# A change to a kernel

A Trainium2 kernel in Tile for eight cores. Each change is traced through the code before it is run; then its result is given, and at the end why.

## The inputs

From the reference program:

~~~python
D_MODEL = 2048
BATCH = 1
SEQ = 256
DEPTH = 2
PLE_DIM = 256
D_FF = 4 * D_MODEL
EPS = 1e-6
SB_HEADS = 8
SB_HEAD_DIM = D_MODEL // (2 * SB_HEADS)
SB_BLOCK = 128
SB_W = SB_HEADS * SB_HEAD_DIM
GLA_HEADS = 8
GLA_DV = D_MODEL // (2 * GLA_HEADS)
GLA_DK = GLA_DV // 2
GLA_GATE_RANK = 16
GLA_TAU = 16.0
GLA_CHUNK = 64
GLA_K = GLA_HEADS * GLA_DK
GLA_V = GLA_HEADS * GLA_DV
AB_SPLITS = [SB_W, 2 * SB_W, 3 * SB_W, 3 * SB_W + GLA_K, 3 * SB_W + 2 * GLA_K,
             3 * SB_W + 2 * GLA_K + GLA_V, 3 * SB_W + 2 * GLA_K + GLA_V + GLA_GATE_RANK]
AB_IN = 3 * SB_W + 2 * GLA_K + 2 * GLA_V + GLA_GATE_RANK
AB_OUT = SB_W + GLA_V
SSD_INNER = 2 * D_MODEL
SSD_HEAD_DIM = 64
SSD_HEADS = SSD_INNER // SSD_HEAD_DIM
SSD_GROUPS = 8
SSD_STATE = 128
SSD_CONV = 4
SSD_CHUNK = 128
SSD_BC = SSD_GROUPS * SSD_STATE
SSD_CONV_DIM = SSD_INNER + 2 * SSD_BC
SSD_IN = SSD_INNER + SSD_CONV_DIM + SSD_HEADS
kernel_name = "hybrid_stickbreak_gla_ssd_block"
F32 = jnp.float32
~~~

The reference program's inputs, by name, type and shape, before any split over the cores:

~~~text
x: bfloat16 [1, 256, 2048]
p: bfloat16 [2, 1, 256, 256]
norm_mix: bfloat16 [2, 2048]
norm_mlp: bfloat16 [2, 2048]
ab_w_in: bfloat16 [1, 2048, 6160]
ab_w_gate_up: bfloat16 [1, 16, 512]
ab_b_gate: bfloat16 [1, 512]
ab_gla_norm: bfloat16 [1, 128]
ab_w_out: bfloat16 [1, 2048, 2048]
ssd_w_in: bfloat16 [1, 2048, 10304]
ssd_conv_w: bfloat16 [1, 4, 6144]
ssd_conv_b: bfloat16 [1, 6144]
ssd_dt_bias: bfloat16 [1, 64]
ssd_a_log: bfloat16 [1, 64]
ssd_d: bfloat16 [1, 64]
ssd_norm: bfloat16 [1, 4096]
ssd_w_out: bfloat16 [1, 4096, 2048]
mlp_w_up: bfloat16 [2, 2048, 8192]
mlp_w_down: bfloat16 [2, 8192, 2048]
ple_w_proj: bfloat16 [2, 256, 2048]
ple_w_gate: bfloat16 [2, 2048, 2048]
final_norm: bfloat16 [2048]
~~~

## The kernel

This version passes the check below. Parts that the changes do not touch are left out, as marked.

~~~python
from contextlib import ExitStack
import concourse.bass as bass
from concourse import mybir
BF = mybir.dt.bfloat16
F32 = mybir.dt.float32
AF = mybir.ActivationFunctionType
OP = mybir.AluOpType
AX = mybir.AxisListType
C8 = ("core_a", "core_b", "hbm")
GROUPS = [list(range(8))]
D = 2048
EPS = 1e-6
def input_shard_spec():
    return {
        "norm_mlp": (None, C8),
        "ab_w_gate_up": (None, None, C8),
        "ab_b_gate": (None, C8),
        "ab_w_out": (None, None, C8),
        "ssd_dt_bias": (None, C8),
# ... lines 20 to 28 stand in the diff
    }
def kernel(tc, ins, outs):
    nc = tc.nc
    V, S, P, T = nc.vector, nc.scalar, nc.gpsimd, nc.tensor
    out = outs[0]
    es = ExitStack()
    with es:
        cp = es.enter_context(tc.tile_pool(name="const", bufs=1))
        wp = es.enter_context(tc.tile_pool(name="wts", bufs=1))
        ap = es.enter_context(tc.tile_pool(name="act", bufs=2))
        ph1 = ExitStack()
        a1 = ph1.enter_context(tc.tile_pool(name="ph1", bufs=2))
        pp = es.enter_context(tc.tile_pool(name="psum", bufs=8, space=bass.MemoryType.PSUM))
        def psum(shape, dt=F32):
            return pp.tile(shape, dt, name="ps", tag="ps")
        def bc(ap_, shape):
            return ap_.to_broadcast(shape)
        def rcv_tile(w=256):
            big_ = ap.tile([128, 8 * 258], BF, name="rcv", tag="rcv", bufs=4)
            return big_[:, 0:8 * w].rearrange("p (r f) -> p r f", r=8)
# ... lines 49 to 51 left out
        def wdma(out_ap, in_ap, depth=4):
            i = nc.sync.dma_start(out=out_ap, in_=in_ap)
            if gate_on[0] is not None:
                tc.add_manual_dep(i.ins, gate_on[0].ins.name,
                                  mybir.DependencyInfo(mybir.DependencyClass.Sync, mybir.DependencyReason.DATA),
                                  reason="weights behind the exchanges")
                gate_on[0] = None
            if len(chain) >= depth:
                tc.add_manual_dep(i.ins, chain[-depth].ins.name,
                                  mybir.DependencyInfo(mybir.DependencyClass.Sync, mybir.DependencyReason.DATA),
                                  reason="pace weight loads")
            chain.append(i)
            return i
        gate_on = [None]
        def rowsrc(a):
            return a.rearrange("(k p) c -> p k c", p=128)
        def sdma(out_ap, in_ap):
            nc.sync.dma_start(out=out_ap, in_=in_ap)
        def load_blk(shape, tag, src, kstep, cstep, bufs=None, name=None, depth=4, depth2=None):
            w = wp.tile(shape, BF, name=name or tag, tag=tag, bufs=bufs)
            for c in range(0, shape[2], cstep):
                for k in range(0, shape[1], kstep):
                    wdma(w[:, k:k + kstep, c:c + cstep], src[:, k:k + kstep, c:c + cstep],
                         depth2 if depth2 and 2 * c >= shape[2] else depth)
            return w
        def xload(t):
# ... lines 78 to 84 stand in the diff
        sdma(g0r[16:17, :], ins["ab_gla_norm"][:, :])
        xs.append(xload(1))
        pid = nc.sync.partition_id()
        win = wp.tile([128, 16, 784], BF, name="win", tag="W1")
        wsrc = ins["ab_w_in"][0].rearrange("(k p) c -> p k c", p=128)
        GQ, GK, GV, GL, SQ, SK, GO, SV = 0, 64, 128, 256, 272, 400, 528, 656
        wdma(win[:, :, GL:GL + 16], wsrc[:, :, 5120:5136], 3)
        wdma(win[:, :, GK:GK + 64], wsrc[:, :, bass.ds(pid * 64 + 3584, 64)], 3)
        wdma(win[:, :, GV:GV + 128], wsrc[:, :, bass.ds(pid * 128 + 4096, 128)], 3)
        wgu = cp.tile([32, 64], BF, name="wgu")
        sdma(wgu[0:16, :], ins["ab_w_gate_up"][0])
        sdma(wgu[16:17, :], ins["ab_b_gate"][:, :])
        wdma(win[:, :, GQ:GQ + 64], wsrc[:, :, bass.ds(pid * 64 + 3072, 64)], 3)
        wdma(win[:, :, SQ:SQ + 128], wsrc[:, :, bass.ds(pid * 128, 128)], 3)
        xo = []
        for t in range(2):
            xo_t = a1.tile([128, 256], BF, name="xo_t")
            sdma(xo_t[:], ins["x"][0, t * 128:(t + 1) * 128, bass.ds(pid * 256, 256)])
            xo.append(xo_t)
        wdma(win[:, :, SK:SK + 128], wsrc[:, :, bass.ds(pid * 128 + 1024, 128)], 3)
        prm = cp.tile([64, 128], BF, name="prm")
        V.memset(prm[:], 0.0)
        sdma(prm[16:20, :], ins["norm_mlp"].rearrange("l (j p) -> (l j) p", p=128))
        sdma(prm[20:22, :], ins["norm_mix"][1, bass.ds(pid * 256, 256)].rearrange("(j p) -> j p", p=128))
        wdma(win[:, :, GO:GO + 128], wsrc[:, :, bass.ds(pid * 128 + 5136, 128)], 3)
        sdma(prm[23:27, :], ins["ssd_norm"][0].rearrange("(j p) -> j p", p=128))
        cw = ins["ssd_conv_w"][0]
        for k in range(2):
            sdma(prm[27 + k * 6:31 + k * 6, :], cw[k, bass.ds(pid * 512, 512)].rearrange("(j p) -> j p", p=128))
        wdma(win[:, :, SV:SV + 128], wsrc[:, :, bass.ds(pid * 128 + 2048, 128)], 3)
        for k in range(2, 4):
# ... lines 116 to 122 stand in the diff
        cbv = ins["ssd_conv_b"][0]
        sdma(prm[51:55, :], cbv[bass.ds(pid * 512, 512)].rearrange("(j p) -> j p", p=128))
        sdma(prm[55:56, :], cbv[bass.ds(pid * 128 + 4096, 128)].rearrange("(j p) -> j p", p=128))
# ... lines 126 to 132 stand in the diff
        sdma(wproj[:], ins["ple_w_proj"].rearrange("l (k p) c -> p l k c", p=128))
        up = [None, None]
        dn = [None, None]
        wg = [None, None]
        up[0] = load_blk([128, 16, 1024], "up", rowsrc(ins["mlp_w_up"][0]), 4, 256, depth2=2)
        rows_b = cp.tile([128, 24], BF, name="rows_b")
        sdma(rows_b[:, 0:8], ins["ssd_dt_bias"][0].partition_broadcast(128))
        sdma(rows_b[:, 8:16], ins["ssd_a_log"][0].partition_broadcast(128))
# ... lines 141 to 148 stand in the diff
        identf = cp.tile([128, 128], F32, name="identf")
        P.memset(identf[:], 0.0)
        aff(identf[:], [[-1, 128]], OP.not_equal, 1.0, 0, 1)
        identb = cp.tile([128, 128], BF, name="identb")
        V.tensor_copy(identb[:], identf[:])
        onesf = cp.tile([128, 128], F32, name="onesf")
        V.memset(onesf[:], 1.0)
        onesb = cp.tile([128, 128], BF, name="onesb")
        V.memset(onesb[:], 1.0)
        neghalf = cp.tile([128, 1], F32, name="neghalf")
        V.memset(neghalf[:], -0.5)
        ge_rc = cp.tile([128, 128], F32, name="ge_rc")
        P.memset(ge_rc[:], 1.0)
        aff(ge_rc[:], [[-1, 128]], OP.is_ge, 0.0, 0, 1)
        le_rc = cp.tile([128, 128], F32, name="le_rc")
        P.memset(le_rc[:], 1.0)
# ... lines 165 to 169 left out
        V.memset(sgn[0:64, :], 1.0)
        V.memset(sgn[64:128, :], -1.0)
        qsc = cp.tile([128, 1], F32, name="qsc")
        V.memset(qsc[0:64, :], 0.125)
        V.memset(qsc[64:128, :], 1.0)
        ga = a1.tile([32, 256], BF, name="ga", bufs=1)
        V.memset(ga[:], 1.0)
        ke = a1.tile([128, 3, 64], BF, name="ke", bufs=1)
        V.memset(ke[:], 0.0)
        g0T = cp.tile([128, 32], F32, name="g0T")
        pps = psum([128, 32], BF)
        T.transpose(pps[:, 0:17], g0r[0:17, :], identb[0:17, 0:17])
        V.tensor_copy(g0T[:, 0:17], pps[:, 0:17])
        xT = a1.tile([128, 16, 256], BF, name="xT", bufs=1)
        h = [None, None]
        r0, sss = [], []
# ... lines 186 to 192 stand in the diff
                ps = psum([128, 4, 128], BF)
                for k in range(4):
                    kk = q * 4 + k
                    T.transpose(ps[:, k, :], xs[t][:, kk * 128:(kk + 1) * 128], identb[:])
                if q != 3:
                    V.tensor_tensor(out=xT[:, q * 4:(q + 1) * 4, t * 128:(t + 1) * 128], in0=ps[:],
                                    in1=bc(g0T[:, q * 4:(q + 1) * 4].unsqueeze(2), [128, 4, 128]), op=OP.mult)
                else:
                    for k in range(4):
                        S.activation(xT[:, 12 + k, t * 128:(t + 1) * 128], ps[:, k, :], AF.Copy, scale=g0T[:, 12 + k:13 + k])
        for t in range(2):
            ss = sss[t]
            V.tensor_scalar(out=ss[:], in0=ss[:], scalar1=1.0 / D, scalar2=EPS, op0=OP.mult, op1=OP.add)
            r_ = ap.tile([128, 1], F32, name="r0")
            P.tensor_tensor(out=r_[:], in0=ss[:], in1=neghalf[:], op=OP.pow)
            r0.append(r_)
        big = cp.tile([128, 128], BF, name="big")
        V.tensor_scalar(out=big[:], in0=ge_rc[:], scalar1=1e30, scalar2=None, op0=OP.mult)
        nbig = cp.tile([128, 128], BF, name="nbig")
        V.tensor_scalar(out=nbig[:], in0=ge_rc[:], scalar1=-1e30, scalar2=None, op0=OP.mult)
        lebd = cp.tile([128, 128], F32, name="lebd")
        V.tensor_copy(lebd[:], le_rc[:])
        V.memset(lebd[0:64, 64:128], 0.0)
        gtbd = cp.tile([128, 128], F32, name="gtbd")
        V.tensor_copy(gtbd[:], gt_rc[:])
        V.memset(gtbd[64:128, 0:64], 0.0)
        cumT = cp.tile([128, 128], F32, name="cumT")
        V.tensor_scalar(out=cumT[:], in0=lebd[:], scalar1=-1.0 / 16, scalar2=None, op0=OP.mult)
        sfxT = cp.tile([128, 128], F32, name="sfxT")
        V.tensor_scalar(out=sfxT[:], in0=gtbd[:], scalar1=-1.0 / 16, scalar2=None, op0=OP.mult)
        le8 = cp.tile([128, 128], F32, name="le8")
        V.tensor_scalar(out=le8[:], in0=le_rc[:], scalar1=0.125, scalar2=None, op0=OP.mult)
        turn = {}
        def lane(key, n):
# ... lines 227 to 237 stand in the diff
            dst = ap.tile([128, 8, 1], F32, name="statg", bufs=4)
            with tc.collective(replica_groups=GROUPS, shared_outs=[dst[:]], sems=1, stream=lane(f"s{t}", 2)) as cc:
                inc = cc.remote_dma_broadcast_einops(dst[:], src[:], remote_sem=cc.sems[0], repeat="R p f -> S p R f")
                cc.wait_inc(cc.sems[0], inc, acquire=[dst[:]])
            return dst
        h1_mark = [None]
        def tok_stat(src):
            sq = ap.tile([128, 2, 128], BF, name="sqh", bufs=1)
            h1_mark[0] = S.activation(sq[:], src[:], AF.Square)
            ps = psum([128, 1])
            for j in range(2):
                T.matmul(ps[:], lhsT=sq[:, j, :], rhs=onesb[:, 0:1], start=(j == 0), stop=(j == 1))
            st = ap.tile([128, 1], F32, name="st", bufs=4)
            V.tensor_copy(st[:], ps[:])
            return st
        def rstd_tok(statg, n, power):
            s = ap.tile([128, 1], F32, name="rs_s", bufs=4)
            V.tensor_reduce(out=s[:], in_=statg[:, :, 0], axis=AX.X, op=OP.add)
            V.tensor_scalar(out=s[:], in0=s[:], scalar1=1.0 / n, scalar2=EPS, op0=OP.mult, op1=OP.add)
# ... lines 257 to 262 left out
        def spread(r):
            return spread_mm(spread_dg(r))
# ... lines 265 to 268 left out
        def spread_mm(dg):
            ps = psum([128, 128])
            T.matmul(ps[:], lhsT=onesf[:], rhs=dg[:], start=True, stop=True)
            rb = ap.tile([128, 128], F32, name="rb", bufs=3)
            S.copy(rb[:], ps[:])
            return rb
# ... lines 275 to 288 left out
        for t in range(2):
# ... lines 290 to 294 left out
            vg.append(v_)
            pst_.append(ps)
        psx = psum([128, 2, 128], BF)
        for t in range(2):
            T.transpose(psx[0:16, t, :], gl_s[:, t, :], identb[:])
# ... lines 300 to 310 left out
        V.tensor_scalar(out=mm[:], in0=psg[:], scalar1=-40.0, scalar2=None, op0=OP.max)
# ... lines 312 to 317 left out
        S.copy(rb0[:], psr[:].rearrange("p t f -> p (t f)"))
# ... lines 319 to 328 left out
        V.scalar_tensor_tensor(out=sqT[:], in0=psSQ[:], scalar=sc, in1=rb0[:], op0=OP.mult, op1=OP.mult)
        V.tensor_scalar(out=nsqT[:], in0=sqT[:], scalar1=-1.0, scalar2=None, op0=OP.mult)
# ... lines 331 to 335 left out
        V.scalar_tensor_tensor(out=egr[:], in0=egq[:], scalar=qsc[:], in1=rb0[:], op0=OP.mult, op1=OP.mult)
# ... lines 337 to 339 left out
        V.tensor_tensor(out=qd[:], in0=psq[0:64, :], in1=egr[0:64, :], op=OP.mult)
        ki = a1.tile([64, 256], BF, name="g_ki", bufs=1)
        V.tensor_tensor(out=ki[:], in0=psq[64:128, :], in1=egr[64:128, :], op=OP.mult)
# ... lines 343 to 346 left out
        V.tensor_tensor(out=skT[:], in0=psSK[:], in1=rb0[:], op=OP.mult)
        QK = [(0, 0), (1, 0), (1, 1)]
        zp = psum([128, 3, 128])
        for i, (q, b) in enumerate(QK):
            T.matmul(zp[:, i, :], lhsT=skT[:, tks[b]], rhs=sqT[:, tks[q]], start=True, stop=(b != q))
            if b == q:
                T.matmul(zp[:, i, :], lhsT=identb[:], rhs=nbig[:], start=False, stop=True)
        sp = a1.tile([128, 3, 128], F32, name="s_sp", bufs=1)
        V.tensor_scalar(out=sp[:], in0=zp[:], scalar1=40.0, scalar2=None, op0=OP.min)
# ... lines 356 to 364 left out
        V.tensor_tensor(out=scT[:], in0=scp[:], in1=bc(lebd[:].unsqueeze(1), V2), op=OP.mult)
        st_b = a1.tile([64, 3, 128], BF, name="g_stb", bufs=1)
        V.tensor_tensor(out=sp[:], in0=zp[:], in1=sp[:], op=OP.max)
        state = None
        for c in range(3):
# ... lines 370 to 372 left out
            else:
                V.scalar_tensor_tensor(out=ns[:], in0=state[:], scalar=egq[0:64, c * 64 + 63:c * 64 + 64],
                                       in1=dst_[0:64, c, :], op0=OP.mult, op1=OP.add)
            S.copy(st_b[:, c, :], ns[:])
# ... lines 377 to 386 left out
        S.activation(sq[:], og[:], AF.Square)
        cps = psum([128, 3, 128])
        for i, (q, b) in enumerate(QK):
            T.matmul(cps[:, i, :], lhsT=skT[:, tks[b]], rhs=nsqT[:, tks[q]], start=True, stop=False)
            if b == q:
                T.matmul(cps[:, i, :], lhsT=identb[:], rhs=big[:], start=False, stop=False)
# ... lines 393 to 398 left out
        V.tensor_scalar(out=rr[:], in0=rrp[:], scalar1=1.0 / 128, scalar2=EPS, op0=OP.mult, op1=OP.add)
# ... lines 400 to 402 left out
        V.tensor_tensor(out=ogn[:], in0=og[:], in1=rr[:], op=OP.mult)
# ... lines 404 to 406 left out
        V.tensor_tensor(out=gg[:], in0=psGO[:], in1=rb0[:], op=OP.mult)
        m1 = a1.tile([128, 256], F32, name="go_m", bufs=1)
        V.tensor_scalar(out=m1[:], in0=gg[:], scalar1=-40.0, scalar2=None, op0=OP.max)
# ... lines 410 to 414 left out
        for t in range(2):
# ... lines 416 to 419 left out
            sv.append(v_)
        V.scalar_tensor_tensor(out=m1[:], in0=gg[:], scalar=g0T[:, 16:17], in1=m1[:], op0=OP.mult, op1=OP.mult)
        pays = []
        for t in range(2):
            pay = ap.tile([128, 258], BF, name="pay", tag="pay", bufs=4)[:, 0:256]
            V.tensor_tensor(out=pay[:, 128:256], in0=ogn[:, tks[t]], in1=m1[:, tks[t]], op=OP.mult)
            pays.append(pay)
        ops = psum([128, 2, 128])
        for t in range(2):
            bl = [i for i, (q, b) in enumerate(QK) if q == t]
            for i in bl:
                T.matmul(ops[:, t, :], lhsT=sv[QK[i][1]][:], rhs=w_[:, i, :], start=(i == bl[0]), stop=(i == bl[-1]))
        for t in range(2):
            V.tensor_copy(pays[t][:, 0:128], ops[:, t, :])
            og_ = rcv_tile()
            gather(t, og_, pays[t])
            hg.append(og_)
# ... lines 437 to 439 left out
        T.transpose(pps[:], prm[:], identb[0:64, 0:64])
        V.tensor_copy(prmT[:], pps[:])
        for t in range(2):
            ps = psum([128, 2, 128], BF)
            for j in range(2):
                T.transpose(ps[:, j, :], xo[t][:, j * 128:(j + 1) * 128], identb[:])
            h[t] = ap.tile([128, 2, 128], F32, name="h", tag="h", bufs=4)
            S.copy(h[t][:], ps[:])
# ... lines 448 to 451 left out
        for l in range(2):
            ps = psum([128, 2, 256], BF)
            for t in range(2):
                for k in range(2):
                    T.transpose(ps[:, k, tks[t]], ptok[:, l, t, k * 128:(k + 1) * 128], identb[:])
            pT = a1.tile([128, 2, 256], BF, name="pT")
            S.copy(pT[:], ps[:])
            pTs.append(pT)
# ... lines 460 to 475 left out
        def send(t, pay):
            rc = rcv_tile()
            gather(t, rc, pay)
            rcv[t] = rc
        def new_pay():
            return ap.tile([128, 258], BF, name="pay", tag="pay", bufs=4)[:, 0:256]
        def jf(x):
            return x.rearrange("p (j f) -> p j f", j=2)
        def send_stat(t):
            stg[t] = gather_stat(t, tok_stat(h[t]))
        rcv = [None, None]
        stg = [None, None]
        for t in range(2):
            ps = psum([128, 2, 128])
            for m in range(2):
                for k in range(16):
                    T.matmul(ps[:, m, :], lhsT=wout[:, k, m * 128:(m + 1) * 128],
                             rhs=hg[t][:, k % 8, (k // 8) * 128:(k // 8 + 1) * 128], start=(k == 0), stop=(k == 15))
            pay = new_pay()
            for j in range(2):
                V.scalar_tensor_tensor(out=pay[:, j * 128:(j + 1) * 128], in0=ps[:, j, :], scalar=prmT[:, 16 + j:17 + j],
                                       in1=hgm[t][:, j, :], op0=OP.mult, op1=OP.add)
            send(t, pay)
            hn = ap.tile([128, 2, 128], F32, name="h", tag="h", bufs=4)
            V.tensor_tensor(out=hn[:], in0=ps[:], in1=h[t][:], op=OP.add)
            h[t] = hn
        for t in range(2):
            send_stat(t)
        ph1.close()
        a2 = es.enter_context(tc.tile_pool(name="ph2", bufs=1, reuse_waits="tile"))
        ssi = wp.tile([128, 16, 776], BF, name="ssi", tag="W1")
        ssrc = ins["ssd_w_in"][0].rearrange("(k p) c -> p k c", p=128)
        XC, BC_, CC, DT = 0, 512, 640, 768
        wdma(ssi[:, :, DT:DT + 8], ssrc[:, :, bass.ds(pid * 8 + 10240, 8)])
        for q in range(8):
            ks = slice(q * 2, q * 2 + 2)
            wdma(ssi[:, ks, XC:XC + 512], ssrc[:, ks, bass.ds(pid * 512 + 4096, 512)])
        for c0, s0 in ((BC_, 8192), (CC, 9216)):
            for k in range(0, 16, 4):
# ... lines 515 to 539 stand in the diff
            a = act[t]
            for b in banks:
                ps = psum([128, 4, 128])
                for m in range(4):
                    mm_ = b * 4 + m
                    if m == 2 and between is not None:
                        between()
                    for k in range(16):
                        T.matmul(ps[:, m, :], lhsT=up[l][:, k, mm_ * 128:(mm_ + 1) * 128],
                                 rhs=rcv[t][:, k // 2, (k % 2) * 128:(k % 2 + 1) * 128], start=(k == 0), stop=(k == 15))
# ... lines 550 to 589 stand in the diff
                hgm[t] = ap.tile([128, 2, 128], F32, name="hgm")
                for j in range(2):
                    V.tensor_scalar(out=hgm[t][:, j, :], in0=hq_[:, j, :], scalar1=prmT[:, 20 + j:21 + j], scalar2=None,
                                    op0=OP.mult)
            else:
                pst = psum([128, 2, 128])
                for j in range(2):
                    T.transpose(pst[:, j, :], hq_[:, j, :], identf[:])
                hqt = ap.tile([128, 256], F32, name="hqt", tag="h", bufs=4)
                V.tensor_tensor(out=hqt[:], in0=pst[:].rearrange("p j f -> p (j f)"), in1=hppt[:, t, :], op=OP.add)
                hq[t] = hqt
        gate_mark = [None]
        def ple_gate(t):
            ps = psum([128, 2, 128])
            for m in range(2):
                for k in range(16):
                    T.matmul(ps[:, m, :], lhsT=wg[0][:, k, m * 128:(m + 1) * 128],
                             rhs=rcv[t][:, k // 2, (k % 2) * 128:(k % 2 + 1) * 128], start=(k == 0), stop=(k == 15))
            th = ap.tile([128, 2, 128], F32, name="th", tag="thrg", bufs=1)
            gate_mark[0] = S.activation(th[:], ps[:], AF.Tanh, scale=0.5)
            pay = new_pay()
            tg = ap.tile([128, 2, 128], F32, name="tg", bufs=1)
            V.tensor_tensor(out=tg[:], in0=th[:], in1=hppg[:, :, tks[t]], op=OP.mult)
            V.tensor_tensor(out=jf(pay[:]), in0=tg[:], in1=hgm[t][:], op=OP.add)
            send(t, pay)
            V.tensor_tensor(out=th[:], in0=th[:], in1=hpp[:, :, tks[t]], op=OP.mult)
            hn = ap.tile([128, 2, 128], F32, name="h", tag="h", bufs=4)
            V.tensor_tensor(out=hn[:], in0=th[:], in1=hq[t][:], op=OP.add)
            h[t] = hn
        mlp_up_r2(0, 0)
        rowf = cp.tile([128, 24], F32, name="rowf")
        V.tensor_copy(rowf[:], rows_b[:])
        a_neg = cp.tile([128, 8], F32, name="a_neg")
        S.activation(a_neg[:], rowf[:, 8:16], AF.Exp)
        V.tensor_scalar(out=a_neg[:], in0=a_neg[:], scalar1=-1.0, scalar2=None, op0=OP.mult)
        dhalf = cp.tile([128, 8], F32, name="dhalf")
        V.tensor_scalar(out=dhalf[:], in0=rowf[:, 16:24], scalar1=0.5, scalar2=None, op0=OP.mult)
        diag = a2.tile([128, 30, 128], BF, name="diag")
# ... lines 628 to 640 stand in the diff
        pss_ = [None]
        def fm(t, c0, ps_ap):
            for k in range(16):
                T.matmul(ps_ap, lhsT=ssi[:, k, c0:c0 + 128],
                         rhs=rcv[t][:, k // 2, (k % 2) * 128:(k % 2 + 1) * 128], start=(k == 0), stop=(k == 15))
        def tm(t, rhs, ps_ap):
            for k in range(16):
                T.matmul(ps_ap, lhsT=rcv[t][:, k // 2, (k % 2) * 128:(k % 2 + 1) * 128],
                         rhs=rhs(k), start=(k == 0), stop=(k == 15))
        in_ps = [None, None]
        lws = [None, None]
        def in_x(t):
            psd = psum([128, 512])
            tm(t, lambda k: ssi[:, k, DT:DT + 8], psd[:, 0:8])
            ps = psum([128, 4, 128])
            for i in range(4):
                fm(t, XC + i * 128, ps[:, i, :])
            r = rstd_tok(stg[t], D, -0.5)
# ... lines 659 to 661 left out
        def in_x2(t):
            psd, ps, dg = in_ps[t]
            r = rst[t]
            rb = spread_mm(dg)
# ... lines 666 to 669 left out
            V.tensor_tensor(out=xc[:, 0:4, 3:131], in0=ps[:], in1=bc(rb[:].unsqueeze(1), [128, 4, 128]), op=OP.mult)
            xcs[t] = xc
            dx = a2.tile([128, 8], F32, name="dx", bufs=2)
            V.scalar_tensor_tensor(out=dx[:], in0=psd[:, 0:8], scalar=r[:], in1=rowf[:, 0:8], op0=OP.mult, op1=OP.add)
# ... lines 674 to 683 left out
        def in_dt2(t):
# ... lines 685 to 687 left out
            V.tensor_scalar(out=w1[:], in0=u[:], scalar1=1.0, scalar2=-1.0, op0=OP.add, op1=OP.add)
            eq = a2.tile([128, 8], F32, name="d_eq", bufs=1)
            V.tensor_scalar(out=eq[:], in0=w1[:], scalar1=0.0, scalar2=None, op0=OP.is_equal)
            V.tensor_tensor(out=w1[:], in0=w1[:], in1=eq[:], op=OP.add)
# ... lines 692 to 696 left out
            V.tensor_tensor(out=lw[:], in0=lw[:], in1=eq[:], op=OP.add)
            dt_ = a2.tile([128, 8], F32, name="d_dt", bufs=2)
            V.scalar_tensor_tensor(out=dt_[:], in0=dx[:], scalar=0.0, in1=lw[:], op0=OP.max, op1=OP.add)
# ... lines 700 to 703 left out
        def in_bc(t, between=None):
# ... lines 705 to 710 left out
            V.tensor_tensor(out=xc[:, 4:6, 3:131], in0=ps[:], in1=bc(rb[:].unsqueeze(1), [128, 2, 128]), op=OP.mult)
# ... lines 712 to 714 left out
        def in_z(t):
            psz = psum([128, 512])
            tm(t, lambda k: wz[k // 8][:, k % 8, :], psz[:])
            pszs[t] = psz
        def in_z_ev(t):
# ... lines 720 to 725 left out
            V.scalar_tensor_tensor(out=zs[:], in0=zt[:], scalar=1.0, in1=psz[:], op0=OP.add, op1=OP.mult)
            zss[t] = zs
            rhs_[t] = rh
        def conv(t):
            xc = xcs[t]
            xs2 = a2.tile([128, 6, 128], BF, name="xs2", bufs=2)
            for i0, n in ((4, 2), (0, 4)):
                ps = psum([128, 4, 128])
                for i in range(n):
                    for k in range(4):
                        T.matmul(ps[:, i, :], lhsT=diag[:, k * 6 + i0 + i, :], rhs=xc[:, i0 + i, k:k + 128],
                                 start=(k == 0), stop=False)
                    T.matmul(ps[:, i, :], lhsT=diag[:, 24 + i0 + i, :], rhs=onesb[:], start=False, stop=True)
                tn = a2.tile([128, 4, 128], F32, name="c_tn", tag="f2k", bufs=2)
                S.activation(tn[:, 0:n, :], ps[:, 0:n, :], AF.Tanh, scale=0.5)
                V.scalar_tensor_tensor(out=xs2[:, i0:i0 + n, :], in0=tn[:, 0:n, :], scalar=1.0, in1=ps[:, 0:n, :],
                                       op0=OP.add, op1=OP.mult)
            xs2s[t] = xs2
        ees, cbs = [None, None], [None, None]
        dms = [None, None]
        def seg_dm(t):
            da = das[t]
            dms[t] = []
            for b in range(2):
                dm = a2.tile([128, 4, 128], F32, name="dm", tag="f2k", bufs=2)
                V.tensor_tensor(out=dm[:], in0=bc(gt_rc[:].unsqueeze(1), [128, 4, 128]),
                                in1=bc(da[:, b * 4:b * 4 + 4].unsqueeze(2), [128, 4, 128]), op=OP.mult)
                dms[t].append(dm)
# ... lines 754 to 763 left out
        def ssd_cb(t):
# ... lines 765 to 769 left out
            for i in range(4):
                T.transpose(pst[:, i, :], xs2[:, i, :], identb[:])
            xtk = a2.tile([128, 8, 64], BF, name="xtk", bufs=1)
            S.copy(xtk[:].rearrange("p h e -> p (h e)"), pst[:].rearrange("p i f -> p (i f)"))
# ... lines 774 to 776 left out
        def ssd_cb_ev(t):
# ... lines 778 to 782 left out
            V.tensor_tensor(out=ee[:], in0=ee[:], in1=bc(cbm[:].unsqueeze(1), [128, 8, 128]), op=OP.mult)
            xdt = a2.tile([128, 8, 64], BF, name="xdt", bufs=1)
            V.tensor_tensor(out=xdt[:], in0=xtk[:], in1=bc(dts[t][:].unsqueeze(2), [128, 8, 64]), op=OP.mult)
            yd = a2.tile([128, 8, 64], BF, name="yd", bufs=1)
            V.tensor_tensor(out=yd[:], in0=xtk[:], in1=bc(dhalf[:].unsqueeze(2), [128, 8, 64]), op=OP.mult)
            yos = []
            if t == 1:
# ... lines 790 to 792 left out
                V.tensor_tensor(out=yo[:], in0=pso[:], in1=bc(dec[:].unsqueeze(2), [128, 8, 64]), op=OP.mult)
                ydo = a2.tile([128, 8, 64], BF, name="ydo", tag="xtk", bufs=1)
                V.tensor_tensor(out=ydo[:], in0=yd[:], in1=yo[:], op=OP.add)
                yd = ydo
            else:
                xdd = a2.tile([128, 8, 64], BF, name="xdd", tag="xdd", bufs=1)
                V.tensor_tensor(out=xdd[:], in0=xdt[:], in1=bc(dec[:].unsqueeze(2), [128, 8, 64]), op=OP.mult)
                pss_[0] = xdd
            cbs[t] = (xdt, yd)
        def ssd_ym(t):
            xdt, yd = cbs[t]
            ee = ees[t]
            psy = psum([128, 8, 64])
            for hh in range(8):
                T.matmul(psy[:, hh, :], lhsT=ee[:, hh, :], rhs=xdt[:, hh, :], start=True, stop=False)
                T.matmul(psy[:, hh, :], lhsT=identb[:], rhs=yd[:, hh, :], start=False, stop=True)
            y2 = a2.tile([128, 512], BF, name="y2", bufs=1)
            V.scalar_tensor_tensor(out=y2[:], in0=psy[:].rearrange("p h e -> p (h e)"), scalar=rhs_[t][:], in1=zss[t][:],
                                   op0=OP.mult, op1=OP.mult)
            y2s[t] = y2
        def ssd_yf(t):
            y2 = y2s[t]
            psT = psum([128, 4, 128], BF)
            for i in range(4):
                T.transpose(psT[:, i, :], y2[:, i * 128:(i + 1) * 128], identb[:])
# ... lines 818 to 823 stand in the diff
            stg[t] = gather_stat(t, sy)
        def ssd_state():
            psb = psum([128, 128], BF)
            T.transpose(psb[:], xs2s[0][:, 4, :], identb[:])
            btk = a2.tile([128, 128], BF, name="btk", bufs=1)
            S.copy(btk[:], psb[:])
            pss = psum([128, 512])
            T.matmul(pss[:], lhsT=btk[:], rhs=pss_[0][:].rearrange("p h e -> p (h e)"), start=True, stop=True)
            prev = a2.tile([128, 512], BF, name="prev", tag="xdd", bufs=1)
# ... lines 833 to 855 stand in the diff
        def ssd_pre2(t):
            rb = spread_mm(pdg[t])
            rb_m[t] = rb
            rg = ap.tile([128, 2, 128], F32, name="rg", tag="thrg", bufs=1)
            hgm[t] = ap.tile([128, 2, 128], F32, name="hgm")
            for j in range(2):
                g = prmT[:, 18 + j:19 + j]
                V.tensor_scalar(out=rg[:, j, :], in0=rb[:], scalar1=g, scalar2=None, op0=OP.mult)
                V.tensor_scalar(out=hgm[t][:, j, :], in0=h[t][:, j, :], scalar1=g, scalar2=None, op0=OP.mult)
# ... lines 865 to 873 stand in the diff
            V.tensor_tensor(out=jf(pay[:]), in0=tg[:], in1=hgm[t][:], op=OP.add)
            send(t, pay)
            hn = ap.tile([128, 2, 128], F32, name="h", tag="h", bufs=4)
            V.tensor_tensor(out=hn[:], in0=ps[:], in1=bc(rb[:].unsqueeze(1), [128, 2, 128]), op=OP.mult)
# ... lines 878 to 888 stand in the diff
        in_dt2(0)
        conv(0)
        seg_dm(0)
        in_z(0)
        seg_mm(0)
        in_z_ev(0)
        ssd_cb(0)
        send_stat(1)
        ssd_cb_ev(0)
        in_x(1)
        ssd_ym(0)
# ... lines 900 to 913 stand in the diff
        ssd_cb_ev(1)
        in_z_ev(1)
# ... lines 916 to 937 stand in the diff
                T.matmul(ps[:], lhsT=rcv[t][:, k // 2, (k % 2) * 128:(k % 2 + 1) * 128], rhs=wg[1][:, k, :],
                         start=(k == 0), stop=(k == 15))
            th = ap.tile([128, 256], F32, name="th", tag="thrg", bufs=1)
            S.activation(th[:], ps[:], AF.Tanh, scale=0.5)
            V.tensor_tensor(out=th[:], in0=th[:], in1=hppt[:, t, :], op=OP.mult)
            hn = ap.tile([128, 256], F32, name="hn", tag="h", bufs=4)
            V.tensor_tensor(out=hn[:], in0=th[:], in1=hq[t][:], op=OP.add)
            pay = ap.tile([128, 129], F32, name="payf", tag="pay", bufs=4)
            jy = ap.tile([128, 258], BF, name="pay", tag="pay", bufs=4)[:, 0:256]
            S.activation(jy[:], hn[:], AF.Square, accum_out=pay[:, 128:129])
            V.tensor_tensor(out=pay[:, 0:128].bitcast(BF), in0=hn[:], in1=gfin[:], op=OP.mult)
            rc = ap.tile([128, 8, 129], F32, name="rcf", tag="rcv", bufs=4)
            gather(t, rc, pay)
            return rc
        def finish(t, rc):
            s = ap.tile([128, 1], F32, name="rs_s", bufs=4)
            V.tensor_reduce(out=s[:], in_=rc[:, :, 128], axis=AX.X, op=OP.add)
# ... lines 955 to 967 stand in the diff
~~~

## The check

Each version is built for the chip and then run in the instruction-level simulator with its race detector on. The run must end, and the outputs must be finite and agree with the reference within bounds. A version can fail by a data race, a semaphore race, a deadlock, NaN or inf, wrong values, a read of memory that it has not written, or a refusal by the build. The simulator fills memory that was never written with NaN and refuses most reads of bytes that still belong to an earlier tile. Tile gives a tile its slot at its first write; tiles of one tag take their slots in the order in which the code first writes them, while other ready work may be reordered; a deadlock over slots is found when the kernel is built.

## Change 1, to the kernel above

~~~diff
--- before.py
+++ after.py
@@ -20,9 +20,9 @@
         "ssd_a_log": (None, C8),
         "ssd_d": (None, C8),
         "ssd_norm": (None, C8),
-        "ssd_w_out": (None, C8, None),
+        "ssd_w_out": (None, None, C8),
         "mlp_w_up": (None, None, C8),
-        "mlp_w_down": (None, C8, None),
+        "mlp_w_down": (None, None, C8),
         "ple_w_proj": (None, None, C8),
         "ple_w_gate": (None, None, C8),
         "final_norm": (C8,),
@@ -78,7 +78,18 @@
             x_t = ap.tile([128, 8 * 258], BF, name="rcv", tag="rcv", bufs=4)[:, 0:D]
             sdma(x_t[:], ins["x"][0, t * 128:(t + 1) * 128, :])
             return x_t
-        junks = [ap.tile([128, D], BF, name="junk", tag="payr", bufs=2) for _ in range(2)]
+        def buf8(name):
+            return ap.tile([128, 2 * D], BF, name=name, tag="payr", bufs=1)
+        junk = buf8("junk")
+        junks = [junk[:, 0:D], junk[:, D:2 * D]]
+        def load_dn(l, depth):
+            w = wp.tile([128, 64, 256], BF, name="dn", tag="dn")
+            src = rowsrc(ins["mlp_w_down"][l])
+            for b in range(2):
+                for r in range(8):
+                    k = r * 8 + b * 4
+                    wdma(w[:, k:k + 4, :], src[:, k:k + 4, :], depth)
+            dn[l] = w
         xs = [xload(0)]
         g0r = cp.tile([32, 128], BF, name="g0r")
         sdma(g0r[0:16, :], ins["norm_mix"][0].rearrange("(k p) -> k p", p=128))
@@ -116,7 +127,7 @@
             sdma(prm[27 + k * 6:31 + k * 6, :], cw[k, bass.ds(pid * 512, 512)].rearrange("(j p) -> j p", p=128))
         for i in range(2):
             sdma(prm[31 + i:31 + i + 19:6, :], cw[:, bass.ds(pid * 128 + 4096 + 1024 * i, 128)])
-        wout = wp.tile([128, 16, 256], BF, name="wout", tag="w8", bufs=4)
+        wout = wp.tile([128, 16, 256], BF, name="wout", tag="w8a")
         wos = rowsrc(ins["ab_w_out"][0])
         for k in range(0, 8, 4):
             wdma(wout[:, k:k + 4, :], wos[:, k:k + 4, :])
@@ -126,7 +137,7 @@
         sdma(prm[56:57, :], cbv[bass.ds(pid * 128 + 5120, 128)].rearrange("(j p) -> j p", p=128))
         for k in range(8, 16, 4):
             wdma(wout[:, k:k + 4, :], wos[:, k:k + 4, :])
-        ptw = ap.tile([128, D], BF, name="ptw", tag="payr", bufs=2)
+        ptw = buf8("ptw")
         ptok = ptw[:, 0:1024].rearrange("p (l t c) -> p l t c", l=2, t=2)
         sdma(ptok[:], ins["p"][:, 0].rearrange("l (t q) c -> q l t c", q=128))
         wproj = ptw[:, 1024:2048].rearrange("p (l k c) -> p l k c", l=2, k=2)
@@ -141,8 +152,8 @@
         sdma(rows_b[:, 16:24], ins["ssd_d"][0].partition_broadcast(128))
         gfin = cp.tile([128, 256], BF, name="gfin")
         sdma(gfin[:], ins["final_norm"][:].partition_broadcast(128))
-        dn[0] = load_blk([128, 8, 2048], "dn", rowsrc(ins["mlp_w_down"][0]), 4, 256)
-        wg[0] = load_blk([128, 16, 256], "w8", rowsrc(ins["ple_w_gate"][0]), 4, 256, bufs=4, name="wg")
+        load_dn(0, 4)
+        wg[0] = load_blk([128, 16, 256], "w8b", rowsrc(ins["ple_w_gate"][0]), 4, 256, name="wg")
         def aff(tile_ap, pattern, cmp, fill, base, cm):
             P.affine_select(out=tile_ap, in_=tile_ap, pattern=pattern, compare_op=cmp, fill=fill, base=base,
                             channel_multiplier=cm)
@@ -186,7 +197,7 @@
         for t in range(2):
             junk = junks[t]
             ss = ap.tile([128, 1], F32, name="ss")
-            S.activation(junk[:], xs[t][:], AF.Square, accum_out=ss[:])
+            S.activation(junk, xs[t][:], AF.Square, accum_out=ss[:])
             sss.append(ss)
         for t in range(2):
             for q in range(4):
@@ -227,11 +238,11 @@
             turn[key] = turn.get(key, -1) + 1
             return f"{key}{turn[key] % n}"
         def gather(t, dst, src):
-            with tc.collective(replica_groups=GROUPS, shared_outs=[dst[:]], sems=1, stream=lane(f"m{t}", 3)) as cc:
+            with tc.collective(replica_groups=GROUPS, shared_outs=[dst[:]], sems=1, stream=lane(f"m{t}", 4)) as cc:
                 inc = cc.remote_dma_broadcast_einops(dst[:], src[:], remote_sem=cc.sems[0], repeat="R p f -> S p R f")
                 cc.wait_inc(cc.sems[0], inc, acquire=[dst[:]])
         def a2a(t, dst, src):
-            with tc.collective(replica_groups=GROUPS, shared_outs=[dst[:]], sems=1, stream=lane(f"m{t}", 3)) as cc:
+            with tc.collective(replica_groups=GROUPS, shared_outs=[dst[:]], sems=1, stream=lane(f"m{t}", 4)) as cc:
                 inc = cc.remote_dma_broadcast_einops(dst[:], src[:], remote_sem=cc.sems[0], rearrange="R p S f -> S p R f")
                 cc.wait_inc(cc.sems[0], inc, acquire=[dst[:]])
         def gather_stat(t, src):
@@ -515,25 +526,34 @@
                 ks = slice(k, k + 4)
                 wdma(ssi[:, ks, c0:c0 + 128], ssrc[:, ks, bass.ds(pid * 128 + s0, 128)], 2)
         wz = []
-        for q in range(2):
-            wz_ = wp.tile([128, 8, 512], BF, name="wz", tag="w8", bufs=4)
-            for q2 in range(4):
-                wdma(wz_[:, q2 * 2:q2 * 2 + 2, :],
-                     ssrc[:, q * 8 + q2 * 2:q * 8 + q2 * 2 + 2, bass.ds(pid * 512, 512)], 2)
-            wz.append(wz_)
         wso = []
         wos2 = rowsrc(ins["ssd_w_out"][0])
+        def load_wz():
+            for q, tag in enumerate(("w8c", "w8d")):
+                w = wp.tile([128, 8, 512], BF, name="wz", tag=tag)
+                for k in range(0, 8, 2):
+                    wdma(w[:, k:k + 2, :], ssrc[:, q * 8 + k:q * 8 + k + 2, bass.ds(pid * 512, 512)], 2)
+                wz.append(w)
         def load_wso():
-            for q in range(2):
-                w = wp.tile([128, 2, 2048], BF, name="wso", tag="w8", bufs=4)
-                for k in range(2):
-                    for c in range(0, D, 1024):
-                        wdma(w[:, k, c:c + 1024], wos2[:, 2 * q + k, c:c + 1024], 3)
+            for q, tag in enumerate(("w8a", "w8b")):
+                w = wp.tile([128, 16, 256], BF, name="wso", tag=tag)
+                for k in range(0, 16, 4):
+                    wdma(w[:, k:k + 4, :], wos2[:, 16 * q + k:16 * q + k + 4, :], 3)
                 wso.append(w)
         act = [None, None]
         r2 = [None, None]
         hq = [None, None]
-        payr = [None, None]
+        segs = [[None, None], [None, None]]
+        dps = [None, None]
+        gx = [None]
+        def seg_buf(l, t, b):
+            if (l, t, b) in ((0, 1, 1), (1, 1, 0)):
+                w = buf8("seg")
+            elif l == 1 and t == 0:
+                return gx[0][:, 1 + b]
+            else:
+                w = wp.tile([128, 2 * D], BF, name="seg", tag={(0, 0, 0): "w8c", (0, 0, 1): "w8d", (0, 1, 0): "w8a", (1, 1, 1): "w8d"}[l, t, b])
+            return w[:].rearrange("p (r f) -> p r f", r=8)
         def mlp_up(l, t, banks=(0, 1), between=None):
             if banks[0] == 0:
                 act[t] = ap.tile([128, 8, 128], BF, name="act")
@@ -550,40 +570,35 @@
                 rl = ap.tile([128, 4, 128], BF, name="relu")
                 S.activation(rl[:], ps[:], AF.Relu)
                 V.tensor_tensor(out=a[:, b * 4:b * 4 + 4, :], in0=rl[:], in1=rl[:], op=OP.mult)
+                seg = seg_buf(l, t, b)
+                gather(t, seg, a[:, b * 4:b * 4 + 4, :].rearrange("p m f -> p (m f)"))
+                segs[t][b] = seg
         def mlp_up_r2(l, t):
             mlp_up(l, t, (0,))
             dg = spread_dg(rstd_tok(stg[t], D, -1))
             mlp_up(l, t, (1,))
             r2[t] = spread_mm(dg)
-        def mlp_down(l, t, banks):
+        def mlp_down(l, t, banks=(0, 1)):
             if banks[0] == 0:
-                payr[t] = ap.tile([128, 8, 256], BF, name="payr", tag="payr", bufs=2)
-            pay = payr[t]
+                dps[t] = psum([128, 2, 128])
+            ps = dps[t]
             for b in banks:
-                ps = psum([128, 4, 128])
-                for m in range(4):
-                    mm_ = b * 4 + m
-                    for k in range(8):
-                        T.matmul(ps[:, m, :], lhsT=dn[l][:, k, mm_ * 128:(mm_ + 1) * 128], rhs=act[t][:, k, :],
-                                 start=(k == 0), stop=(k == 7))
-                V.tensor_tensor(out=pay[:, 2 * b:2 * b + 2, :].rearrange("p s (j f) -> p (s j) f", j=2), in0=ps[:],
-                                in1=bc(r2[t][:].unsqueeze(1), [128, 4, 128]), op=OP.mult)
-            if banks[-1] == 3:
-                rc = rcv_tile()
-                a2a(t, rc, pay)
-                rcv[t] = rc
+                for m in range(2):
+                    for r in range(8):
+                        for q in range(4):
+                            T.matmul(ps[:, m, :], lhsT=dn[l][:, r * 8 + b * 4 + q, m * 128:(m + 1) * 128],
+                                     rhs=segs[t][b][:, r, q * 128:(q + 1) * 128], start=(b == 0 and r == 0 and q == 0),
+                                     stop=(b == 1 and r == 7 and q == 3))
         def mlp_sum(l, t):
-            ps = psum([128, 256])
-            for r in range(8):
-                T.matmul(ps[:], lhsT=identb[:], rhs=rcv[t][:, r, :], start=(r == 0), stop=(r == 7))
-            pay = ap.tile([128, 258], BF, name="pay", tag="pay", bufs=4)[:, 0:256]
-            hv = h[t][:].rearrange("p j f -> p (j f)")
-            V.tensor_tensor(out=pay[:], in0=ps[:], in1=hv, op=OP.add)
+            pay = new_pay()
+            ds = ap.tile([128, 2, 128], F32, name="tg", bufs=1)
+            V.tensor_tensor(out=ds[:], in0=dps[t][:], in1=bc(r2[t][:].unsqueeze(1), [128, 2, 128]), op=OP.mult)
+            V.tensor_tensor(out=jf(pay), in0=ds[:], in1=h[t][:], op=OP.add)
             rc = rcv_tile()
             gather(t, rc, pay)
             rcv[t] = rc
             hq_ = ap.tile([128, 2, 128], F32, name="hq")
-            V.tensor_tensor(out=hq_[:].rearrange("p j f -> p (j f)"), in0=ps[:], in1=hv, op=OP.add)
+            V.tensor_tensor(out=hq_[:], in0=ds[:], in1=h[t][:], op=OP.add)
             if l == 0:
                 V.tensor_tensor(out=hq_[:], in0=hq_[:], in1=hpp[:, :, tks[t]], op=OP.add)
                 hq[t] = hq_
@@ -628,13 +643,14 @@
         for i in range(30):
             V.tensor_scalar(out=diag[:, i, :], in0=identb[:], scalar1=prmT[:, 27 + i:28 + i], scalar2=None, op0=OP.mult)
         mlp_up_r2(0, 1)
-        mlp_down(0, 0, (0, 1, 2, 3))
-        mlp_down(0, 1, (0, 1))
+        mlp_down(0, 0)
         mlp_sum(0, 0)
-        mlp_down(0, 1, (2, 3))
+        load_wz()
+        mlp_down(0, 1)
+        mlp_sum(0, 1)
         ple_gate(0)
-        mlp_sum(0, 1)
         send_stat(0)
+        ple_gate(1)
         xcs, dts, das, zss, rhs_ = [None] * 2, [None] * 2, [None] * 2, [None] * 2, [None] * 2
         rst, rbs, xs2s, y2s, yTs = [None] * 2, [None] * 2, [None] * 2, [None] * 2, [None] * 2
         rb_m = [None, None]
@@ -818,6 +834,9 @@
             yT = a2.tile([128, 4, 128], BF, name="yT", tag="xtk", bufs=1)
             V.tensor_tensor(out=yT[:], in0=psT[:], in1=bc(prmT[:, 23:27].unsqueeze(2), [128, 4, 128]), op=OP.mult)
             yTs[t] = yT
+            yb = buf8("yg")[:].rearrange("p (r f) -> p r f", r=8) if t == 0 else gx[0][:, 0]
+            gather(t, yb, yT[:].rearrange("p i f -> p (i f)"))
+            yg[t] = yb
             sy = ap.tile([128, 1], F32, name="st", bufs=4)
             jy = psum([128, 512])
             S.activation(jy[:], y2[:], AF.Square, accum_out=sy[:])
@@ -833,23 +852,13 @@
             S.activation(prev[:], pss[:], AF.Copy, scale=0.125)
             pss_[0] = prev
         def ssd_out(t):
-            yT = yTs[t]
-            pay = ap.tile([128, 8, 256], BF, name="payr", tag="payr", bufs=2)
-            for b in range(4):
-                ps = psum([128, 4, 128])
-                for m in range(4):
-                    mm_ = b * 4 + m
-                    for k in range(4):
-                        T.matmul(ps[:, m, :], lhsT=wso[k // 2][:, k % 2, mm_ * 128:(mm_ + 1) * 128], rhs=yT[:, k, :],
-                                 start=(k == 0), stop=(k == 3))
-                dst = pay[:, 2 * b:2 * b + 2, :].rearrange("p s (j f) -> p (s j) f", j=2)
-                if b % 2 == 0:
-                    S.copy(dst, ps[:])
-                else:
-                    V.tensor_copy(dst, ps[:])
-            rc = rcv_tile()
-            a2a(t, rc, pay)
-            rcv[t] = rc
+            ps = psum([128, 2, 128])
+            for m in range(2):
+                for k in range(32):
+                    T.matmul(ps[:, m, :], lhsT=wso[k // 16][:, k % 16, m * 128:(m + 1) * 128],
+                             rhs=yg[t][:, k // 4, (k % 4) * 128:(k % 4 + 1) * 128], start=(k == 0), stop=(k == 31))
+            dps[t] = ps
+        yg = [None, None]
         rgs, pdg = [None, None], [None, None]
         def ssd_pre(t):
             pdg[t] = spread_dg(rstd_tok(stg[t], 4096, -0.5))
@@ -865,9 +874,7 @@
             rgs[t] = rg
         def ssd_sum(t):
             rb = rb_m[t]
-            ps = psum([128, 2, 128])
-            for r in range(8):
-                T.matmul(ps[:].rearrange("p j f -> p (j f)"), lhsT=identb[:], rhs=rcv[t][:, r, :], start=(r == 0), stop=(r == 7))
+            ps = dps[t]
             pay = new_pay()
             tg = ap.tile([128, 2, 128], F32, name="tg", bufs=1)
             V.tensor_tensor(out=tg[:], in0=ps[:], in1=rgs[t][:], op=OP.mult)
@@ -878,11 +885,10 @@
             V.tensor_tensor(out=hn[:], in0=hn[:], in1=h[t][:], op=OP.add)
             h[t] = hn
         in_x(0)
-        ple_gate(1)
         gate_on[0] = gate_mark[0]
         load_wso()
         up[1] = load_blk([128, 16, 1024], "up", rowsrc(ins["mlp_w_up"][1]), 4, 256, depth=3)
-        dn[1] = load_blk([128, 8, 2048], "dn", rowsrc(ins["mlp_w_down"][1]), 4, 256, depth=3)
+        load_dn(1, 3)
         in_x2(0)
         in_dt(0)
         in_bc(0)
@@ -900,14 +906,15 @@
         in_x2(1)
         in_dt(1)
         in_bc(1, between=lambda: ssd_yf(0))
+        gx[0] = wp.tile([128, 3, 8, 512], BF, name="gx", tag="W1")
         in_dt2(1)
         ssd_state()
-        ssd_out(0)
+        conv(1)
         ssd_pre(0)
-        conv(1)
         ssd_pre2(0)
         seg_dm(1)
         seg_mm(1)
+        ssd_out(0)
         ssd_sum(0)
         ssd_cb(1)
         in_z(1)
@@ -916,22 +923,22 @@
         mlp_up(1, 0, (0,), between=lambda: ssd_ym(1))
         ssd_yf(1)
         send_stat(0)
-        ssd_out(1)
-        ssd_pre(1)
         dg0 = spread_dg(rstd_tok(stg[0], D, -1))
         mlp_up(1, 0, (1,))
+        ssd_pre(1)
+        r2[0] = spread_mm(dg0)
         ssd_pre2(1)
-        r2[0] = spread_mm(dg0)
+        ssd_out(1)
         ssd_sum(1)
-        mlp_down(1, 0, (0, 1))
+        mlp_down(1, 0, (0,))
         send_stat(1)
         gate_on[0] = h1_mark[0]
-        wg[1] = load_blk([128, 16, 256], "w8", rowsrc(ins["ple_w_gate"][1]), 4, 256, bufs=4, name="wg", depth=2)
+        wg[1] = load_blk([128, 16, 256], "w8c", rowsrc(ins["ple_w_gate"][1]), 4, 256, name="wg", depth=2)
         mlp_up_r2(1, 1)
-        mlp_down(1, 0, (2, 3))
-        mlp_down(1, 1, (0, 1))
+        mlp_down(1, 0, (1,))
         mlp_sum(1, 0)
-        mlp_down(1, 1, (2, 3))
+        mlp_down(1, 1)
+        mlp_sum(1, 1)
         def ple_last(t):
             ps = psum([128, 256])
             for k in range(16):
@@ -955,13 +962,13 @@
             V.tensor_scalar(out=s[:], in0=s[:], scalar1=1.0 / D, scalar2=EPS, op0=OP.mult, op1=OP.add)
             r = ap.tile([128, 1], F32, name="rs_r", bufs=4)
             P.tensor_tensor(out=r[:], in0=s[:], in1=neghalf[:], op=OP.pow)
-            o = ap.tile([128, 8, 256], BF, name="o", tag="payr", bufs=2)
+            o = ob[:, t * D:(t + 1) * D].rearrange("p (r f) -> p r f", r=8)
             for q in range(2):
                 V.tensor_scalar(out=o[:, q * 4:q * 4 + 4, :], in0=rc[:, q * 4:q * 4 + 4, 0:128].bitcast(BF), scalar1=r[:], scalar2=None,
                                 op0=OP.mult)
                 nc.sync.dma_start(out=out[0, t * 128:(t + 1) * 128, q * 1024:(q + 1) * 1024],
                                   in_=o[:, q * 4:q * 4 + 4, :].rearrange("p r f -> p (r f)"))
+        ob = buf8("o")
         f0 = ple_last(0)
-        mlp_sum(1, 1)
         finish(0, f0)
         finish(1, ple_last(1))
~~~

### Trace

1. Hunks in order:
   - Sharding: `ssd_w_out` and `mlp_w_down` become column-sharded.
   - `buf8`: tag `payr` goes from two 4 KiB slots to one 8 KiB slot; `junks` become halves of one tile; `load_dn` writes a `[128, 64, 256]` tile.
   - `wout` moves to tag `w8a`, `ptw` to `buf8`, `wg[0]` to `w8b`; `dn[0]` is loaded by `load_dn`.
   - The activation writes `junk` as an AP.
   - Lanes of `gather` and `a2a` go from 3 to 4.
   - `load_wz`, `load_wso`: tags `w8c`/`w8d` and `w8a`/`w8b`; `seg_buf` is added.
   - `mlp_up` gathers each bank of activations; `mlp_down` contracts all 64 row blocks into `dps[t]`; `mlp_sum` reads `dps[t]`.
   - Layer 0 order changes: `load_wz` is placed, and `ple_gate(1)` is moved before `in_x(0)`.
   - `ssd_yf` gathers `yT`; `ssd_out` contracts 32 blocks; `ssd_sum` reads `dps[t]`.
   - `gx` is added on `W1`; the layer 1 order changes; `ob` replaces `o`.

2. Space. `payr`: 2 × 4096 before, 1 × 8192 now. `w8`: 4 × 8192 before, four tags of 8192 now. `dn`: 8·2048·2 = 32768 before, 64·256·2 = 32768 now. `gx`: 3·8·512·2 = 24576, below `win` at 16·784·2 = 25088. SBUF does not grow, so this closes.

3. Does any single-slot tag have an older tile that is read after the newer tile's first write?
   - `w8a`: `wout` is read in the `hg` loop; `seg(0,1,0)` is written in `mlp_up_r2(0,1)` and read in `mlp_down(0,1)`; `wso[0]` comes in `load_wso()` after that.
   - `w8b`: `wg[0]` is last read by `ple_gate(1)`, now before `load_wso()`.
   - `w8c`: `seg(0,0,0)` is read in `mlp_down(0,0)`, then `load_wz()`; `wz[0]` is last read by `in_z(1)`, then `wg[1]`.
   - `w8d`: `seg(0,0,1)`, `wz[1]`, then `seg(1,1,1)` after `in_z(1)`.
   - `payr`: `junk`, `ptw`, `seg(0,1,1)`, `yg` of t=0, `seg(1,1,0)`, `ob`. `yg[0]` is read by `ssd_out(0)`, before `mlp_up_r2(1,1)`; `seg(1,1,0)` is read by `mlp_down(1,1)`, before `finish`. The last readers of `ptw` are in left-out lines.
   - `W1`: `ssi` is last read by `in_bc(1)`; `gx` is first written later.
   No printed line closes a slot cycle.

4. Are the new names set before use? `gx[0]` is assigned before `mlp_up(1, 0, (0,))` and `ssd_yf(1)`; `ssd_yf(0)` takes the `buf8` branch. `yg = [None, None]` runs before any call of `ssd_yf`. `new_pay` and `jf` are defined before `mlp_sum` is called. `gate_mark[0]` is set by `ple_gate`. This closes.

5. Indices of the down projection. Core r owns up-columns r·1024 to r·1024+1023, so its block m is global row block r·8+m. `gather` places core r's `a[:, b*4:b*4+4, :]` at `seg[:, r]`, 512 wide. The matmul pairs `dn[l][:, r * 8 + b * 4 + q, ...]` with `segs[t][b][:, r, q * 128:(q + 1) * 128]`: r=0, b=0, q=0 gives block 0; r=3, b=1, q=2 gives 30; r=7, b=1, q=3 gives 63. `load_dn` writes k = r·8+b·4 to k+3 for both b, all 64 blocks. Pairing is right.

6. Indices of the SSD output. Rows 4096/128 = 32 blocks; `wso[k // 16][:, k % 16]` and `yg[t][:, k // 4, (k % 4)*128...]` agree: k=0 is core 0 block 0, k=17 is core 4 block 1, k=31 is core 7 block 3. This closes.

7. PSUM groups in `ssd_out`. `for m in range(2)` is outside and `for k in range(32)` inside, `start=(k == 0)`. Group m=0 has all its 32 additions before m=1 starts. The start of m=1 clears bits, not data, so column half 0 keeps its finished sum. This closes.

8. PSUM groups in `mlp_down`. `dps[t] = psum([128, 2, 128])` is 2·128·4 = 1024 bytes in one 2 KiB bank. The nest is b, then m, then r, then q, with `start=(b == 0 and r == 0 and q == 0)`. Does each half's group finish before another start in that bank? By hand for `mlp_down(0, 0)`:
   - b=0, m=0: r=0, q=0 starts; 31 more add. Columns 0–127 hold the sum of 32 blocks, bits set.
   - b=0, m=1: r=0, q=0 has start true again. The Trainium skill's PSUM page states that such a matmul clears the written bits over the whole 2 KiB bank in the quadrants written. The output covers all 128 partitions, so the bits of columns 0–127 are cleared too; data stays. Columns 128–255 then get 32 blocks with bits set.
   - b=1, m=0: r=0, q=0 has start false. Bits of columns 0–127 are clear, so the same page says it overwrites. The b=0 sum is lost; the next 31 add onto the new value.
   - b=1, m=1: bits of columns 128–255 are still set, as no start came since; all 64 blocks are summed.
   So half m=0 holds only blocks with b=1, 32 of 64, while half m=1 is right.

9. Could something restore the lost half? All these matmuls are on TensorE, which keeps matmuls in program order according to the Trainium skill's TensorE page, and every matmul between b=0 and b=1 for m=0 includes the m=1 start. No copy of `ps` is taken between the banks; `mlp_sum` reads `dps[t][:]` once, after b=1. In layer 1, `mlp_down(1, 0, (0,))` and `(1,)` are split calls on the same tile, with the same result. The fault occurs in all four (l, t) pairs, on all eight cores, on every schedule.

10. Size and kind of the error. In `mlp_sum`, `ds` = `dps[t]` × `r2[t]` is added to `h[t]`. For 128 of each core's 256 channels, half of the squared-ReLU contributions are missing. These are finite numbers, since every PSUM word is written: no NaN and no unwritten read. The damage reaches the payload, the residual `hq_`, the SSD mixer and the second layer.

11. Could a race or refusal come first? `mlp_sum` has one PSUM input per vector instruction (`dps[t]`, with `r2[t]` in SBUF). `ssd_sum` multiplies `ps` by `rgs[t]`, in SBUF. `ds` takes tag `tg`, one slot; its last reader is the `hq_` addition in the same call, before the next `tg`. Long-held `dps` tiles occupy at most two of eight banks, and no tile waiting on them blocks their own readers. Eight message lanes in place of six raise the stream count; the printed lines set no limit on it.

12. Remaining order. `mlp_sum(1, 1)` moved before `ple_last(0)`: tag `h`, four slots, then holds two `hqt` and two `hn`, the older `h` tiles being freed by `mlp_sum`. Tag `rcv` has fewer tiles than before, as the exchanged partial sums are gone. Nothing closes a cycle.

13. Weighing. The one certain fault is step 8: a second start in a bank whose first group is still open, so that the first half's partial sum is overwritten. On a chip it is deterministic, raises no hardware error and gives finite numbers. The forecast is a completed run whose outputs disagree with the reference; the unseen slot readers and the lane count leave a small chance of an earlier stop.

Verdict before the run: it gives wrong values (chance of passing: 4 in 100).

### Result

The version deadlocked.

~~~text
concourse.bass_interp.DeadlockException: Deadlock detected!
Tile rcv_691 (needed by I-693, InstRemoteDMABroadcastHostgenTriggerAnt from kernel.py::241) is waiting for a slot of tag 'rcv' (without tag= or offset=, a tile's tag is its name) of pool 'act' (bufs=4); all of that tag's slots are held by rcv_113, rcv_118, rcv_591, rcv_598.
Tile junk_112 (needed by I-243, InstActivation from kernel.py::200) is waiting for a slot of tag 'payr' of pool 'act' (bufs=1); all of that tag's slots are held by ptw_157.
Tile ssi_773 (needed by I-774, InstDMACopy from kernel.py::53) is waiting for a slot of tag 'W1' of pool 'wts' (bufs=1); all of that tag's slots are held by win_122.
If the tiles on a line above must be live at the same time, raise bufs= for their tag or give some of them another tag.
Core 0, ins I-245, InstActivation from kernel.py::200 deadlocked waiting for instruction I-243, InstActivation from kernel.py::200 to start in instruction I-245
Core 0, ins I-269, InstActivation from kernel.py::213 deadlocked waiting for instruction I-245, InstActivation from kernel.py::200 to start in instruction I-269
Core 0, ins I-270, InstActivation from kernel.py::213 deadlocked waiting for instruction I-269, InstActivation from kernel.py::213 to start in instruction I-270
Core 0, ins I-271, InstActivation from kernel.py::213 deadlocked waiting for instruction I-269, InstActivation from kernel.py::213 to start in instruction I-271
Core 0, ins I-297, InstActivation from kernel.py::213 deadlocked waiting for instruction I-296, InstA
~~~

## Trying a fix

junk_112 waits for the only `payr` slot, held by ptw_157. The sync DMA into `ptok` stands before the activation that first writes `junk`, so `ptw` takes the slot although `buf8("junk")` is called earlier. Two slots hid this; `bufs=1` set it off. `ptw` is read by later transposes, which likely queue behind `xs` work; ScalarE stalls at I-243. Thus rcv_113 and rcv_118 (`xs`) stay held, and rcv_691 and ssi_773 (behind win_122) are consequences. The message is cut after I-297. The scratch needs a slot free until its activations: `w8c` has 8192 bytes and is first used by `seg(0,0,0)`. The `dps` fault of step 8 remains: its second start clears the first half's bits, so each half gets its own bank.

~~~diff
--- before.py
+++ after.py
@@ -81,5 +81,5 @@
         def buf8(name):
             return ap.tile([128, 2 * D], BF, name=name, tag="payr", bufs=1)
-        junk = buf8("junk")
+        junk = wp.tile([128, 2 * D], BF, name="junk", tag="w8c")
         junks = [junk[:, 0:D], junk[:, D:2 * D]]
         def load_dn(l, depth):
@@ -581,5 +581,5 @@
         def mlp_down(l, t, banks=(0, 1)):
             if banks[0] == 0:
-                dps[t] = psum([128, 2, 128])
+                dps[t] = [psum([128, 128]) for _ in range(2)]
             ps = dps[t]
             for b in banks:
@@ -587,5 +587,5 @@
                     for r in range(8):
                         for q in range(4):
-                            T.matmul(ps[:, m, :], lhsT=dn[l][:, r * 8 + b * 4 + q, m * 128:(m + 1) * 128],
+                            T.matmul(ps[m][:], lhsT=dn[l][:, r * 8 + b * 4 + q, m * 128:(m + 1) * 128],
                                      rhs=segs[t][b][:, r, q * 128:(q + 1) * 128], start=(b == 0 and r == 0 and q == 0),
                                      stop=(b == 1 and r == 7 and q == 3))
@@ -593,5 +593,6 @@
             pay = new_pay()
             ds = ap.tile([128, 2, 128], F32, name="tg", bufs=1)
-            V.tensor_tensor(out=ds[:], in0=dps[t][:], in1=bc(r2[t][:].unsqueeze(1), [128, 2, 128]), op=OP.mult)
+            for m in range(2):
+                V.tensor_tensor(out=ds[:, m, :], in0=dps[t][m][:], in1=r2[t][:], op=OP.mult)
             V.tensor_tensor(out=jf(pay), in0=ds[:], in1=h[t][:], op=OP.add)
             rc = rcv_tile()
~~~

`junk` is first written before any other tile of `w8c` and read by nobody, so its slot frees before `seg(0,0,0)`; SBUF keeps its 8192 bytes for the tag. Each half of the down projection now has one start and one stop in its own bank. A split `mlp_down` holds two of eight PSUM banks across `mlp_up_r2(1, 1)`, which leaves six. The remaining risk is a later slot or exchange fault that the early deadlock hid. Chance of passing: 74 in 100.

The patched version passed the check.

The pass confirms that the build found a slot order and that the outputs agree with the reference; the patched version was not run on a chip. The patch cures the deadlock and, by the PSUM page, the fault of step 8, and keeps the change. It gives up one more PSUM bank for each `dps[t]` of `mlp_down` and one more vector instruction per `mlp_sum`. Tag `w8d`, free until `seg(0,0,1)`, would also have held `junk`. Neither half of the patch was run alone, and that `ptw`'s readers queue behind `xs` work rests partly on left-out lines.

## Why change 1 failed

The deciding rule is the stated one: a tile gets its slot at its first write, and tiles of one tag are first written in code order. Before the change `payr` had two slots, so `ptw` could hold one while the junks used the other in turn.

The second fault turns on the PSUM page: a start clears the written bits of the whole bank in the quadrants written, so a group still open there loses its partial sum.

On a chip. The build stops while the instructions are being ordered, so no program exists and nothing reaches a chip.

The trace in hindsight. Step 3 went wrong. It listed the tag as "`junk`, `ptw`, `seg(0,1,1)`...", the order of the tile() calls, without checking first writes. Its note that the last readers of `ptw` are left out also missed the printed `ptok` transposes, which stand after the Square in the code and, queued behind `xs` work, keep `ptw` in the slot when `junk` needs it. Its line "No printed line closes a slot cycle" is therefore false, and so is step 12's "Nothing closes a cycle". Step 1 noted that the tag fell from two slots to one, but step 2 compared only the bytes, 2 × 4096 with 1 × 8192, and no step asked what the lost slot does to `ptw` and `junk`. Step 13's completed run falls with this, and so does its claim that step 8 is the one certain fault.

Step 8's fault agrees with the PSUM page, but no run showed it: the build stopped first, and the patched version, which passed, no longer has it.

To carry over. When a change leaves a tag fewer slots, order its tiles by first write in the code, not by tile() call, and check that no reader of a tile depends on the writer of the tile that waits for its slot.
